# A change to a kernel

A Trainium2 kernel in Tile. Each change is traced through the code before it is run; then its result is given, and at the end why.

## The inputs

From the reference program:

~~~python
D_MODEL = 2048
BATCH = 1
SEQ = 256
DEPTH = 1
CHUNK = 64
Q_BLOCK = 128
MIX_WIDTH = D_MODEL
DIFF_HEADS = 4
DIFF_QK_DIM = 128
DIFF_V_DIM = 2 * DIFF_QK_DIM
DIFF_WIDTH = DIFF_HEADS * DIFF_V_DIM
GMLP_CHUNK = 128
GMLP_GROUPS = 8
GMLP_GROUP_DIM = 128
GMLP_WIDTH = GMLP_GROUPS * GMLP_GROUP_DIM
IN_DIM = 3 * DIFF_HEADS * 2 * DIFF_QK_DIM // 2 * 2 // 2 * 1 + 0
IN_DIM = 2 * (DIFF_HEADS * 2 * DIFF_QK_DIM) + DIFF_WIDTH + 2 * GMLP_WIDTH
NUM_BUCKETS = 32
MAX_DISTANCE = 128
FFN_HIDDEN = ((8 * D_MODEL // 3 + 255) // 256) * 256
PLE_DIM = 256
EPS = 1e-6
NEG_INF = -1e30
N_META = 16
POOL_WIDTH = D_MODEL
POOL_WINDOWS = (2, 4, 8, 16)
N_POOL_GROUPS = len(POOL_WINDOWS)
POOL_GROUP = POOL_WIDTH // N_POOL_GROUPS
CONV_WIDTH = D_MODEL
CONV_K = 3
N_BRANCHES = 2
FFN_HIDDEN_2 = ((8 * D_MODEL // 3 + 255) // 256) * 256
IN_PROJ_WIDTH = POOL_WIDTH + 3 * CONV_WIDTH + N_BRANCHES * D_MODEL
_drawn_inputs = setup_inputs
def setup_inputs(seed=0):
    out = dict(first_inputs(seed))
    for name, value in second_inputs(seed + 1).items():
        if name != "x":
            out[name + "_2"] = value
    return out
def setup_inputs(seed=0):
    import zlib
    import numpy as np
    out = dict(_drawn_inputs(seed))
    spreads = {}
    factors = {'lambda_k1': 2.957,
     'lambda_q2': 2.884,
     'gmlp_ln_b': 7.168,
     'norm_mix_g_2': 2.977,
     'b_gate_2': 8.0,
     'pool_scale_2': 30.933,
     'norm_ffn_g_2': 14.984,
     'norm_final_g_2': 7.719}
    for name, (base, spread) in spreads.items():
        noise = np.random.default_rng([zlib.crc32(name.encode()), seed]).standard_normal(out[name].shape)
        drawn = base * np.exp(spread * noise) if base else spread * noise
        out[name] = __import__('jax').numpy.asarray(drawn.astype(out[name].dtype))
    for name, factor in factors.items():
        out[name] = (out[name] * factor).astype(out[name].dtype)
    return out
~~~

## The kernel

This version passes the check below.

~~~python
import contextlib
import math
import numpy as np
import concourse.bass as bass
import concourse.tile as tile
from concourse import mybir
F32 = mybir.dt.float32
F32R = mybir.dt.float32r
I32 = mybir.dt.int32
AF = mybir.ActivationFunctionType
ALU = mybir.AluOpType
AX = mybir.AxisListType
P = 128
T = 256
D = 2048
KD = D // P
META = 16
TM = META + T
H = 4
HID = 5632
BLOCKS = (16, 16, 12)
EPS = 1e-6
NEG = -1e30
STEP = 1024
CHUNK = 2048
AHEAD = 3
RAW_BUFS = 4
COLS = {}
_n = 0
for _name, _w in (
    ("attn_g", 16), ("ffn_g", 16), ("fin_g", 16), ("mix_g2", 16), ("ffn_g2", 16),
    ("pool_s", 16), ("b_gate", 32), ("conv", 48), ("fin_g2", 16), ("subln", 2), ("lam", 4),
    ("ln_g", 8), ("ln_b", 8),
):
    COLS[_name] = (_n, _n + _w)
    _n += _w
NCOLS = _n
def plan():
    units = []
    def a(kind, w, c0, kt, k0=0, nc=256, **kw):
        units.append(dict(kind=kind, w=w, c0=c0, kt=kt, k0=k0, nc=nc, **kw))
    for j in range(2):
        a("v", "w_in", 2048 + 512 * j, 16, nc=512, j=j)
    for j in range(2):
        a("zg", "w_in", 4096 + 512 * j, 16, nc=512, j=j)
    for h in range(H):
        a("q", "w_in", 256 * h, 16, h=h)
        a("k", "w_in", 1024 + 256 * h, 16, h=h)
    for p in range(4):
        a("zu", "w_in", 3072 + 256 * p, 16, p=p)
    for p in range(8):
        a("out", "w_out", 256 * p, 16, p=p)
    t0 = 0
    for b, n in enumerate(BLOCKS):
        for p in range(n // 2):
            c = t0 * P + 256 * p
            a("w1", "ffn_w1", c, 16, p=p)
            a("w3", "ffn_w3", c, 16, p=p)
        for p in range(8):
            a("w2", "ffn_w2", 256 * p, n, k0=t0 * P, p=p, last=b == len(BLOCKS) - 1)
        t0 += n
    for p in range(8):
        a("up", "pl_w_up", 256 * p, 2, p=p)
        a("gate", "pl_w_gate", 256 * p, 16, p=p)
    for g in range(4):
        for q in range(2):
            a("u2", "w_in_2", 512 * g + 256 * q, 16, g=g, p=2 * g + q)
        for q in range(2):
            a("ga2", "w_in_2", 8192 + 512 * g + 256 * q, 16, p=2 * g + q)
        for q in range(2):
            a("pool2", "pool_w_2", 256 * q, 4, k0=512 * g, g=g, p=2 * g + q)
    for p in range(8):
        a("gc2", "w_in_2", 4096 + 256 * p, 16, p=p)
        a("v2", "w_in_2", 6144 + 256 * p, 16, p=p)
        a("gb2", "w_in_2", 2048 + 256 * p, 16, p=p)
    for p in range(8):
        a("gbr2", "w_in_2", 10240 + 256 * p, 16, p=p)
    for p in range(8):
        a("conv2", "conv_out_w_2", 256 * p, 16, p=p)
    for p in range(8):
        a("o2", "w_o_2", 256 * p, 16, p=p)
    t0 = 0
    for b, n in enumerate(BLOCKS):
        for p in range(n // 2):
            c = t0 * P + 256 * p
            a("w1b", "w_gate_up_2", c, 16, p=p)
            a("w3b", "w_gate_up_2", HID + c, 16, p=p)
        for p in range(8):
            a("w2b", "w_down_2", 256 * p, n, k0=t0 * P, p=p, last=b == len(BLOCKS) - 1)
        t0 += n
    steps = []
    for u in units:
        per = min(STEP // u["nc"], u["kt"])
        u["steps"] = u["kt"] // per
        for i in range(u["steps"]):
            steps.append(dict(u=u, i=i, kt=i * per, nk=per, size=per * u["nc"]))
    chunks = []
    for n, s in enumerate(steps):
        if n < 2 or not chunks or chunks[-1]["size"] + s["size"] > CHUNK or n == 2:
            off = chunks[-1]["off"] + P * chunks[-1]["size"] if chunks else 0
            chunks.append(dict(off=off, size=0))
        s["chunk"], s["at"] = len(chunks) - 1, chunks[-1]["size"]
        chunks[-1]["size"] += s["size"]
    return units, steps, chunks
def t5_buckets():
    rel = np.arange(-255, 128)
    n = np.abs(rel)
    edges = [8, 12, 16, 23, 32, 46, 64, 91]
    large = np.zeros_like(n) + 7
    for e in edges:
        large += n >= e
    return np.where(rel > 0, 16, 0) + np.where(n < 8, n, np.minimum(large, 15))
class Kernel:
    def __init__(self, tc, a, out):
        self.tc, self.nc, self.a, self.out = tc, tc.nc, a, out
        self.units, self.steps, self.chunks = plan()
    def col(self, name, i, n=1):
        o = COLS[name][0] + i
        return self.cols[:, o:o + n]
    def tmp(self, shape, tag, bufs=2, dt=F32):
        return self.tp.tile(shape, dt, tag=tag, name=tag, bufs=bufs)
    def misc(self):
        return self.pm.tile([P, 512], F32, tag="misc", name="misc", bufs=2)
    def rsqrt(self, m, out):
        v = self.nc.vector
        t = self.tmp([P, META], "ct", 1)[:, :m.shape[1]]
        v.tensor_scalar(t.bitcast(I32), m.bitcast(I32), 1, None, ALU.logical_shift_right)
        v.tensor_scalar(out.bitcast(I32), t.bitcast(I32), -1, 0x5F3759DF, ALU.mult, ALU.add)
        for _ in range(3):
            v.tensor_tensor(t, out, out, ALU.mult)
            v.scalar_tensor_tensor(t, t, -0.5, m, ALU.mult, ALU.mult)
            v.scalar_tensor_tensor(out, t, 1.5, out, ALU.add, ALU.mult)
    def few(self, name, n=2):
        return self.tmp([P, META], name, 2)[:, :n]
    def sums(self, parts):
        m = self.misc()
        for tt in range(2):
            for i, (x, w) in enumerate(parts):
                self.nc.tensor.matmul(m[:, 2 * tt:2 * tt + 2], x[:, tt * P:(tt + 1) * P], self.sel[:, w],
                                      start=i == 0, stop=i == len(parts) - 1)
        return m[:, 0:4].rearrange("p (t s) -> p s t", s=2)
    def root(self, m, scale):
        a, r = self.few("ca"), self.few("cr")
        self.nc.vector.tensor_scalar(a, m, scale, EPS, ALU.mult, ALU.add)
        self.rsqrt(a, r)
        return r
    def diagonal(self, r):
        d = self.tmp([P, 2, P], "dg", 2)
        for tt in range(2):
            self.nc.vector.tensor_scalar(d[:, tt], self.ident, r[:, tt:tt + 1], None, ALU.mult)
        return d
    def spread(self, d):
        m = self.misc()
        self.nc.tensor.matmul(m[:, :T].rearrange("p (a b) -> p a b", b=P), self.ones, d, start=True, stop=True)
        return m[:, :T]
    def norm_at(self, n, parts, scale, dst):
        w = {}
        def first():
            w["m"] = self.sums(parts())
        def second():
            w["r"] = self.root(w["m"][:, 0], scale)
            w["d"] = self.diagonal(w["r"])
        def third():
            self.nc.scalar.activation(dst, self.spread(w["d"]), AF.Copy)
        for i, fn in enumerate((first, second, third)):
            self.later(n + i, fn)
        return w
    def both(self, x, w=0):
        return [(x[:, 0], w), (x[:, 1], w)]
    def square_last(self):
        sq = self.tmp([P, 2, T], "sq")
        self.nc.scalar.activation(sq, self.h[7], AF.Square)
        return sq
    def bc(self, ap, n):
        return ap.unsqueeze(1).to_broadcast([P, n, ap.shape[-1]])
    def split(self, hi, lo, src):
        self.nc.scalar.activation(hi, src, AF.Copy)
        self.nc.vector.tensor_tensor(lo, src, hi.bitcast(F32), ALU.subtract)
    def split_scaled(self, hi, lo, src, g):
        self.nc.scalar.activation(hi, src, AF.Identity, scale=g)
        self.nc.vector.scalar_tensor_tensor(lo, src, g, hi.bitcast(F32), ALU.mult, ALU.subtract)
    def xs_mv(self, kt):
        return self.xs[kt // 2][:, kt % 2]
    def gs_mv(self, kt, a=META):
        return self.gs[kt // 2][:, kt % 2, :, a:]
    def gs_x(self, p):
        return self.gs[p][:, :, :, META:]
    def split_pair(self, d, src):
        self.split(d[:, :, 0], d[:, :, 1], src)
    def load(self, c):
        ch = self.chunks[c]
        t = self.wp.tile([P, CHUNK], F32, tag="raw", name="raw", bufs=RAW_BUFS)
        n = ch["size"]
        src = self.a["w"][ch["off"]:ch["off"] + P * n].rearrange("(p l) -> p l", l=n)
        self.nc.sync.dma_start(t[:, :n], src)
        self.raw[c] = t
    def split_step(self, n):
        s = self.steps[n]
        src = self.raw[s["chunk"]][:, s["at"]:s["at"] + s["size"]]
        hi = self.wp.tile([P, STEP], F32R, tag="hi", name="hi", bufs=AHEAD + 1)[:, :s["size"]]
        lo = self.wp.tile([P, STEP], F32R, tag="lo", name="lo", bufs=AHEAD + 1)[:, :s["size"]]
        self.split(hi, lo, src)
        s["hi"] = hi.rearrange("p (k c) -> p k c", c=s["u"]["nc"])
        s["lo"] = lo.rearrange("p (k c) -> p k c", c=s["u"]["nc"])
    def acc(self):
        return self.pa.tile([P, 2, 512], F32, tag="acc", name="acc", bufs=3)
    def mm(self, n):
        s = self.steps[n]
        u = s["u"]
        if s["i"] == 0:
            u["ps"] = self.acc()
        if u is self.units[-1]:
            u.setdefault("all", []).append(s)
            return
        ps, hi, lo = u["ps"], s["hi"], s["lo"]
        kind = u["kind"]
        matmul = self.nc.tensor.matmul
        for j in range(s["nk"]):
            kt = s["kt"] + j
            first, last = kt == 0, kt == u["kt"] - 1
            if kind in ("v", "zg"):
                for tt in range(2):
                    x = self.xs_mv(kt)
                    xh, xl = (x[:, i, tt * P:(tt + 1) * P] for i in range(2))
                    matmul(ps[:, tt, :], xh, hi[:, j, :], start=first, stop=False)
                    matmul(ps[:, tt, :], xh, lo[:, j, :], start=False, stop=False)
                    matmul(ps[:, tt, :], xl, hi[:, j, :], start=False, stop=last)
                continue
            for m in range(2):
                self.mm_one(u, s, j, m)
    def mm_one(self, u, s, j, m):
        kind, ps, hi, lo = u["kind"], u["ps"], s["hi"], s["lo"]
        matmul = self.nc.tensor.matmul
        kt = s["kt"] + j
        first, last = kt == 0, kt == u["kt"] - 1
        wh = hi[:, j, m * P:(m + 1) * P]
        wl = lo[:, j, m * P:(m + 1) * P]
        if kind in ("u2", "gc2", "v2"):
            a = 0 if kind == "u2" else META - 2
            x = self.gs_mv(kt, a)
            o = ps[:, m, 0:TM - a]
            matmul(o, wh, x[:, 0, :], start=first, stop=False)
            matmul(o, wh, x[:, 1, :], start=False, stop=False)
            matmul(o, wl, x[:, 0, :], start=False, stop=last)
            return
        x = self.src[kind](u, kt)
        matmul(ps[:, m, :], wh, x, start=first, stop=False)
        matmul(ps[:, m, T:], wl, x[:, 0, :], start=False, stop=last)
    def whole(self, ps, out):
        b = self.tmp([P, 2, T], "half")
        self.nc.scalar.activation(b, ps[:, :, T:], AF.Copy)
        self.nc.vector.tensor_tensor(out, ps[:, :, :T], b, ALU.add)
    def whole_r(self, ps, out, r):
        self.whole(ps, out)
        self.nc.vector.tensor_tensor(out, out, self.bc(r, 2), ALU.mult)
    def add_residual(self, ps, p):
        h = self.h[p]
        self.nc.vector.tensor_tensor(h, ps[:, :, :T], h, ALU.add)
        self.nc.vector.tensor_tensor(h, ps[:, :, T:], h, ALU.add)
    def squares(self, p, acc):
        h = self.h[p]
        if p == 0:
            self.nc.gpsimd.tensor_tensor(acc, h, h, ALU.mult)
        else:
            sq = self.tmp([P, 2, T], "sq")
            self.nc.gpsimd.tensor_tensor(sq, h, h, ALU.mult)
            self.nc.gpsimd.tensor_tensor(acc, acc, sq, ALU.add)
    def at(self, n, fn):
        self.hooks.setdefault(n, []).append(fn)
    def run(self):
        tc, nc = self.tc, self.nc
        with contextlib.ExitStack() as ctx:
            pool = lambda name, **kw: ctx.enter_context(tc.tile_pool(name=name, bufs=1, **kw))
            self.wp, self.cp, self.tp = pool("weights"), pool("const"), pool("temps")
            self.pa = pool("pacc", space=bass.MemoryType.PSUM)
            self.pm = pool("pmisc", space=bass.MemoryType.PSUM)
            ctx.enter_context(tc.manual_schedule())
            self.raw, self.hooks = {}, {}
            self.src = {}
            xs = lambda u, kt: self.xs_mv(kt)
            gs = lambda u, kt: self.gs_mv(kt)
            for k in ("q", "k", "zu", "w1", "w3", "gate", "conv2", "w1b", "w3b"):
                self.src[k] = xs
            for k in ("out", "w2", "ga2", "gb2", "gbr2", "o2", "w2b"):
                self.src[k] = gs
            self.src["up"] = lambda u, kt: self.pt[:, kt]
            self.src["pool2"] = lambda u, kt: self.xs_mv(4 * u["g"] + kt)
            self.block1 = tc.tile_pool(name="block1", bufs=1)
            self.b1 = self.block1.__enter__()
            self.prologue()
            loaded = 0
            n_steps = len(self.steps)
            for n in range(-AHEAD, n_steps):
                ahead = n + AHEAD
                if ahead < n_steps:
                    while loaded < len(self.chunks) and loaded < self.steps[ahead]["chunk"] + RAW_BUFS:
                        for fn in self.hooks.pop(("load", loaded), []):
                            fn()
                        self.load(loaded)
                        loaded += 1
                    for fn in self.hooks.pop(("split", ahead), []):
                        fn()
                    self.split_step(ahead)
                if n < 0:
                    continue
                self.n = n
                self.mm(n)
                for fn in self.hooks.pop(("mm", n), []):
                    fn()
                s = self.steps[n]
                if s["i"] == s["u"]["steps"] - 1:
                    getattr(self, "ev_" + s["u"]["kind"])(s["u"])
                for fn in self.hooks.pop(n, []):
                    fn()
            assert not self.hooks, list(self.hooks)
            self.block2.__exit__(None, None, None)
    def later(self, steps, fn):
        if steps:
            self.at(self.n + steps, fn)
        else:
            fn()
    def prologue(self):
        nc, a = self.nc, self.a
        cp, b1 = self.cp, self.b1
        self.cols = cp.tile([P, NCOLS], F32, name="cols")
        self.ones = cp.tile([P, P], F32, name="ones")
        self.xs = [cp.tile([P, 2, 2, T], F32R, name=f"xs{i}") for i in range(8)]
        self.gs = [cp.tile([P, 2, 2, TM], F32R, name=f"gs{i}") for i in range(8)]
        hs = [cp.tile([P, 4, T], F32, name=f"h{i}") for i in range(4)]
        self.h = [hs[i // 2][:, 2 * (i % 2):2 * (i % 2) + 2] for i in range(8)]
        self.r = cp.tile([P, TM], F32, name="r")
        self.r1 = cp.tile([P, T], F32, name="r1")
        self.acc1 = cp.tile([P, 2, T], F32, name="acc1")
        self.acc2 = cp.tile([P, 2, T], F32, name="acc2")
        self.gg = cp.tile([P, KD], F32, name="gg")
        self.gf2 = cp.tile([P, KD], F32, name="gf2")
        self.rtok = cp.tile([P, 2], F32, name="rtok")
        self.ident = cp.tile([P, P], F32, name="ident")
        self.sel = cp.tile([P, 4, 2], F32, name="sel")
        self.v = b1.tile([P, 2, 1024], F32, name="v")
        self.vn = b1.tile([P, 2, 1024], F32, name="vn")
        self.bias = b1.tile([P, H, T], F32, name="bias")
        self.wst = b1.tile([P, 8, P], F32, name="wst")
        self.bsb = b1.tile([P, 8, P], F32, name="bsb")
        self.rwb = b1.tile([P, 8, P], F32, name="rwb")
        self.subg = b1.tile([P, 2], F32, name="subg")
        self.nlam = b1.tile([P, 1], F32, name="nlam")
        nc.vector.memset(self.ones, 1.0)
        nc.vector.memset(self.sel, 1.0)
        nc.vector.memset(self.sel[:, 0, 1:2], 0.0)
        nc.vector.memset(self.sel[:, 1, 0:1], 0.0)
        nc.scalar.dma_start(self.cols, a["cols"])
        nc.scalar.activation(self.nlam, self.ones[:, 0:1], AF.Copy)
        x = a["x"].rearrange("p (k t) -> p k t", t=T)
        def load_x(p):
            nc.sync.dma_start(self.h[p], x[:, 2 * p:2 * p + 2])
        def prep_x(p):
            self.split_h(self.xs[p], p, self.col("attn_g", 2 * p, 2))
            self.squares(p, self.acc1)
        for p in range(8):
            self.at(("load", (p + 2) // 2 if p > 1 else p), lambda p=p: load_x(p))
            self.at(("split", p), lambda p=p: prep_x(p))
        def norm_x():
            w = self.norm_at(0, lambda: self.both(self.acc1), 1.0 / D, self.r[:, META:])
            self.later(1, lambda: nc.vector.tensor_copy(self.rtok, w["r"]))
        self.at(7, lambda: self.later(1, norm_x))
        def consts1():
            nc.scalar.dma_start(self.wst, a["wst"].rearrange("p (g i) -> p g i", i=P))
            nc.scalar.dma_start(self.bsb, a["bs"].partition_broadcast(P).rearrange("p (g i) -> p g i", i=P))
        self.at(2, lambda: nc.scalar.dma_start(self.ident, a["cst"][:, 0:P]))
        self.at(8, consts1)
        self.at(12, self.consts2)
        self.at(15, self.lam)
        self.at(16, self.bias1)
        self.at(20, self.gate_rows)
        self.at(24, self.meta)
    def consts2(self):
        nc, a = self.nc, self.a
        b1 = self.b1
        self.jm = b1.tile([P, P], F32, name="jm")
        self.oh = b1.tile([P, 384], F32, tag="at", name="oh")[:32]
        self.rb = b1.tile([32, H], F32, name="rb")
        mt = b1.tile([P, 2, T], F32, tag="o", name="mt")
        self.mt, self.msq = (mt[:, i].rearrange("p (k t) -> p k t", t=META) for i in range(2))
        nc.scalar.dma_start(self.rb, a["rel"])
        nc.scalar.dma_start(self.oh, a["onehot"])
        nc.scalar.dma_start(self.jm, a["cst"][:, P:2 * P])
        nc.scalar.dma_start(self.mt, a["meta"].rearrange("p (k t) -> p k t", t=META))
    def lam(self):
        nc, b1 = self.nc, self.b1
        pr = b1.tile([P, 2], F32, name="lam")
        nc.vector.tensor_tensor(pr, self.col("lam", 0, 2), self.col("lam", 2, 2), ALU.mult)
        m = self.misc()
        nc.tensor.matmul(m[:, 0:2], self.ones, pr, start=True, stop=True)
        e = b1.tile([P, 2], F32, name="lame")
        nc.scalar.activation(e, m[:, 0:2], AF.Exp)
        init = 0.8 - 0.6 * math.exp(-0.0)
        nc.vector.scalar_tensor_tensor(self.nlam, e[:, 1:2], init, e[:, 0:1], ALU.subtract, ALU.subtract)
        nc.vector.tensor_scalar(self.subg, self.col("subln", 0, 2), 1.0 - init, None, ALU.mult)
        nc.vector.tensor_tensor(self.gg, self.col("fin_g", 0, KD), self.col("mix_g2", 0, KD), ALU.mult)
        nc.vector.tensor_tensor(self.gf2, self.col("fin_g", 0, KD), self.col("fin_g", 0, KD), ALU.mult)
        nc.vector.tensor_copy(self.sel[:, 2:4, 1], self.gf2[:, KD - 2:])
    def bias1(self):
        nc = self.nc
        m = self.misc()
        nc.tensor.matmul(m[:H, :384], self.rb, self.oh, start=True, stop=True)
        t = self.b1.tile([P, 384], F32, tag="att", name="tb")[:H]
        nc.scalar.activation(t, m[:H, :384], AF.Copy)
        d = self.a["scratch"]
        nc.scalar.dma_start(d, t)
        mh = self.b1.tile([P, H, T], F32, tag="qk", name="mh")
        src = bass.AP(tensor=d.tensor, offset=d.offset, ap=[[1, P], [384, H], [1, T]])
        nc.scalar.dma_start(mh, src)
        def rest():
            for i in range(2):
                m = self.misc()
                mv = m.rearrange("p (h k) -> p h k", k=T)
                nc.tensor.matmul(mv, self.jm, mh[:, 2 * i:2 * i + 2], start=True, stop=True)
                nc.scalar.activation(self.bias[:, 2 * i:2 * i + 2], mv, AF.Copy)
            nc.vector.memset(self.bias[0:64, :, 192:T], NEG)
        self.later(4, rest)
    def gate_rows(self):
        self.nc.vector.memset(self.wst[64:P, :, 0:64], 0.0)
        for i in range(2):
            m = self.misc()
            mv = m.rearrange("p (g i) -> p g i", i=P)
            self.nc.tensor.matmul(mv, self.ones, self.wst[:, 4 * i:4 * i + 4], start=True, stop=True)
            for g in range(4 * i, 4 * i + 4):
                self.nc.vector.scalar_tensor_tensor(self.rwb[:, g], mv[:, g - 4 * i], self.col("ln_b", g), self.bsb[:, g],
                                                    ALU.mult, ALU.add)
    def meta(self):
        nc = self.nc
        mt, sq = self.mt, self.msq
        nc.gpsimd.tensor_tensor(sq, mt, mt, ALU.mult)
        s = self.b1.tile([P, META], F32, name="ms")
        nc.vector.tensor_reduce(s, sq.rearrange("p k t -> p t k"), AX.X, ALU.add)
        m = self.misc()
        nc.tensor.matmul(m[:, :META], self.ones, s, start=True, stop=True)
        a = self.few("ca", META)
        nc.vector.tensor_scalar(a, m[:, :META], 1.0 / D, EPS, ALU.mult, ALU.add)
        self.rsqrt(a, self.r[:, :META])
        g = self.col("mix_g2", 0, KD)
        nc.vector.tensor_tensor(sq, mt, g.unsqueeze(2).to_broadcast([P, KD, META]), ALU.mult)
        for i in range(8):
            d = self.gs[i][:, :, :, :META]
            s = sq[:, 2 * i:2 * i + 2]
            nc.gpsimd.tensor_copy(d[:, :, 0], s)
            nc.gpsimd.tensor_tensor(d[:, :, 1], s, d[:, :, 0].bitcast(F32), ALU.subtract)
    def ev_v(self, u):
        def out():
            for tt in range(2):
                self.nc.scalar.activation(self.v[:, tt, 512 * u["j"]:512 * u["j"] + 512], u["ps"][:, tt], AF.Copy,
                                          scale=self.rtok[:, tt:tt + 1])
        if u["j"] == 0:
            self.later(3, out)
        else:
            out()
    def ev_zg(self, u):
        nc, j = self.nc, u["j"]
        if j == 0:
            self.st = [self.b1.tile([P, 2, 6], F32, name=f"st{tt}") for tt in range(2)]
        for tt in range(2):
            g = self.vn[:, tt, 512 * j:512 * j + 512]
            nc.scalar.activation(g, u["ps"][:, tt], AF.Gelu_apprx_tanh, scale=self.rtok[:, tt:tt + 1])
            nc.vector.bn_stats(self.st[tt][:, j], g)
        if j == 0:
            return
        mv = self.b1.tile([P, 2, 2], F32, name="mv")
        for tt in range(2):
            nc.vector.bn_aggr(mv[:, tt], self.st[tt].rearrange("p a b -> p (a b)"))
        r = self.root(mv[:, :, 1], 1.0)
        for tt in range(2):
            t = self.vn[:, tt]
            nc.vector.tensor_scalar(t, t, mv[:, tt, 0:1], r[:, tt:tt + 1], ALU.subtract, ALU.mult)
    def whole_pool(self, ps, out):
        self.whole(ps, out)
        self.nc.gpsimd.tensor_tensor(out, out, self.bc(self.r[:, META:], 2), ALU.mult)
    def ev_q(self, u):
        self.qk = self.b1.tile([P, 4, T], F32, tag="qk", name="qk")
        self.whole_pool(u["ps"], self.qk[:, 0:2])
    def ev_k(self, u):
        qk, h = self.qk, u["h"]
        self.whole_pool(u["ps"], qk[:, 2:4])
        self.attention(qk, h)
    def attention(self, qk, h):
        nc = self.nc
        v, s, t = nc.vector, nc.scalar, nc.tensor
        b1 = self.b1
        q, k = qk[:, 0:2], qk[:, 2:4]
        parts = ((0, P), (P, 384))
        w = {}
        def scores():
            s0 = self.misc()[:, :2 * P].rearrange("p (m k) -> p m k", k=P)
            s1 = self.misc().rearrange("p (m k) -> p m k", k=T)
            for m in range(2):
                t.matmul(s0[:, m], q[:, m, :P], k[:, m, :P], start=True, stop=True)
            for m in range(2):
                t.matmul(s1[:, m], q[:, m, P:], k[:, m], start=True, stop=True)
            w["s"] = s0, s1
        def softmax():
            lg = w["lg"] = b1.tile([P, 2, 384], F32, tag="lg", name="lg")
            mx, sm = (b1.tile([P, 4], F32, tag=g, name=g) for g in ("mx", "sm"))
            w["sm"] = sm
            b = self.bias[:, h]
            for i, (a, e) in enumerate(parts):
                v.scalar_tensor_tensor(lg[:, :, a:e], w["s"][i], P ** -0.5, self.bc(b[:, P:] if i == 0 else b, 2),
                                       ALU.mult, ALU.add)
                v.tensor_reduce(mx[:, 2 * i:2 * i + 2], lg[:, :, a:e], AX.X, ALU.max)
            v.tensor_scalar(mx, mx, -1.0, None, ALU.mult)
            for i, (a, e) in enumerate(parts):
                for m in range(2):
                    c = slice(2 * i + m, 2 * i + m + 1)
                    s.activation(lg[:, m, a:e], lg[:, m, a:e], AF.Exp, bias=mx[:, c], accum_out=sm[:, c])
        def mix():
            lg, sm = w["lg"], w["sm"]
            v.reciprocal(sm, sm)
            at = w["at"] = b1.tile([P, 384], F32, tag="at", name="at")
            for i, (a, e) in enumerate(parts):
                s0, s1 = (sm[:, 2 * i + m:2 * i + m + 1] for m in range(2))
                v.tensor_scalar(s1, s1, self.nlam, None, ALU.mult)
                v.tensor_scalar(at[:, a:e], lg[:, 0, a:e], s0, None, ALU.mult)
                v.scalar_tensor_tensor(at[:, a:e], lg[:, 1, a:e], s1, at[:, a:e], ALU.mult, ALU.add)
        def turn():
            m = w["t"] = self.misc()
            for i in range(3):
                t.transpose(m[:, i * P:(i + 1) * P], w["at"][:, i * P:(i + 1) * P], self.ident)
        def turned():
            w["att"] = b1.tile([P, 384], F32, tag="att", name="att")
            s.activation(w["att"], w["t"][:, :384], AF.Copy)
        def values():
            m = w["v"] = self.misc().rearrange("p (e t) -> p e t", t=T)
            for e in range(2):
                c = slice(256 * h + P * e, 256 * h + P * (e + 1))
                t.matmul(m[:, e], self.v[:, 0, c], w["att"][:, :T], start=True, stop=False)
                t.matmul(m[:, e, P:], self.v[:, 1, c], w["att"][:, T:], start=False, stop=True)
        def squares():
            w["o"] = b1.tile([P, 2, T], F32, tag="o", name="o")
            w["sq"] = self.tmp([P, 2, T], "sq")
            s.activation(w["sq"], w["v"], AF.Square)
            for e in range(2):
                s.activation(w["o"][:, e], w["v"][:, e], AF.Identity, scale=self.subg[:, e:e + 1])
            w["r"] = b1.tile([P, T], F32, tag="ro", name="ro")
            self.norm_at(2, lambda: self.both(w["sq"]), 0.5 / P, w["r"])
        def scale():
            nc.gpsimd.tensor_tensor(w["o"], w["o"], self.bc(w["r"], 2), ALU.mult)
        def part():
            self.split_pair(self.gs_x(h), w["o"])
        for n, fn in ((2, scores), (3, softmax), (4, mix), (6, turn), (7, turned), (8, values), (9, squares),
                      (14, scale), (16, part)):
            self.later(n, fn)
    def ev_zu(self, u):
        nc, p = self.nc, u["p"]
        v = nc.vector
        m = self.misc().rearrange("p (g t) -> p g t", t=T)
        for g in range(2):
            for tt in range(2):
                gg = 2 * p + g
                nc.tensor.matmul(m[:, g, tt * P:(tt + 1) * P], self.vn[:, tt, gg * P:(gg + 1) * P], self.wst[:, gg],
                                 start=True, stop=True)
        z = self.tmp([P, 2, T], "e1")
        self.whole_r(u["ps"], z, self.r[:, META:])
        nc.scalar.activation(z, z, AF.Gelu_apprx_tanh)
        def gate():
            st = self.tmp([P, 2, T], "e2")
            for g in range(2):
                gg = 2 * p + g
                v.scalar_tensor_tensor(st[:, g].rearrange("p (n i) -> p n i", i=P),
                                       m[:, g].rearrange("p (n i) -> p n i", i=P), self.col("ln_g", gg),
                                       self.bc(self.rwb[:, gg], 2), ALU.mult, ALU.add)
            v.tensor_tensor(z, z, st, ALU.mult)
            self.split_pair(self.gs_x(4 + p), z)
        self.later(1, gate)
    def ev_out(self, u):
        p = u["p"]
        self.opened(u, "ffn_g")
        if p == 7:
            self.block1.__exit__(None, None, None)
            self.block2 = self.tc.tile_pool(name="block2", bufs=1)
            self.b2 = self.block2.__enter__()
            self.pt = self.b2.tile([P, 2, 2, T], F32R, name="pt")
            self.ga = self.b2.tile([P, KD, T], F32, name="ga")
            self.gb = self.b2.tile([P, KD, T], F32, name="gb")
            self.later(20, self.load_p)
    def opened(self, u, g):
        p = u["p"]
        self.add_residual(u["ps"], p)
        if p == 7:
            sq = self.square_last()
            self.norm_at(1, lambda: self.both(self.acc1) + self.both(sq), 1.0 / D, self.r1)
        else:
            self.squares(p, self.acc1)
        self.split_h(self.xs[p], p, self.col(g, 2 * p, 2))
    def split_h(self, d, p, g):
        for k in range(2):
            self.split_scaled(d[:, k, 0], d[:, k, 1], self.h[p][:, k], g[:, k:k + 1])
    def load_p(self):
        pf = self.b2.tile([P, 2, TM], F32, tag="u", name="pf", bufs=2)[:, :, :T]
        self.nc.scalar.dma_start(pf, self.a["p"].rearrange("p (k t) -> p k t", t=T))
        self.later(8, lambda: self.split_pair(self.pt, pf))
    def ev_w1(self, u):
        t = self.tmp([P, 2, T], "e1")
        self.whole_r(u["ps"], t, self.r1)
        self.sl = self.tmp([P, 2, T], "e2")
        self.nc.scalar.activation(self.sl, t, AF.Silu)
    def ev_w3(self, u):
        nc, sl = self.nc, self.sl
        nc.gpsimd.tensor_tensor(sl, sl, self.bc(self.r1, 2), ALU.mult)
        t = self.tmp([P, 2, T], "e1")
        self.whole(u["ps"], t)
        nc.vector.tensor_tensor(t, t, sl, ALU.mult)
        self.split_pair(self.gs_x(u["p"]), t)
    def ev_w2(self, u):
        p = u["p"]
        self.add_residual(u["ps"], p)
        if u["last"]:
            self.split_pair(self.xs[p], self.h[p])
    def ev_up(self, u):
        self.upt = self.b2.tile([P, 2, TM], F32, tag=f"w{u['p'] % 2}", name="up")[:, :, :T]
        self.whole(u["ps"], self.upt)
    def ev_gate(self, u):
        nc, p = self.nc, u["p"]
        h = self.h[p]
        t = self.tmp([P, 2, T], "e1")
        self.whole(u["ps"], t)
        nc.scalar.activation(t, t, AF.Sigmoid)
        nc.vector.tensor_tensor(t, t, self.upt, ALU.mult)
        nc.vector.tensor_tensor(h, h, t, ALU.add)
        if p == 7:
            self.norms2(self.square_last())
        self.split_h(self.gs_x(p), p, self.gg[:, 2 * p:2 * p + 2])
        if p == 7:
            return
        sq = self.acc1 if p == 0 else self.tmp([P, 2, T], "sq")
        nc.gpsimd.tensor_tensor(sq, h, h, ALU.mult)
        if p:
            nc.gpsimd.tensor_tensor(self.acc1, self.acc1, sq, ALU.add)
        def weigh():
            for k in range(2):
                c = self.gf2[:, 2 * p + k:2 * p + k + 1]
                if p == 0:
                    nc.vector.tensor_scalar(self.acc2[:, k], sq[:, k], c, None, ALU.mult)
                else:
                    nc.vector.scalar_tensor_tensor(self.acc2[:, k], sq[:, k], c, self.acc2[:, k], ALU.mult, ALU.add)
        if p:
            self.later(2, weigh)
        else:
            weigh()
    def norms2(self, sq):
        v, w = self.nc.vector, {}
        def first():
            w["m"] = self.sums(self.both(self.acc1, 0) + self.both(self.acc2, 1) + [(sq[:, 0], 2), (sq[:, 1], 3)])
        def second():
            a, r = self.few("ca", 4), self.few("cr", 4)
            v.tensor_scalar(a[:, 0:2], w["m"][:, 0], 1.0 / D, EPS, ALU.mult, ALU.add)
            v.tensor_scalar(a[:, 2:4], a[:, 0:2], EPS, None, ALU.mult)
            v.scalar_tensor_tensor(a[:, 2:4], w["m"][:, 1], 1.0 / D, a[:, 2:4], ALU.mult, ALU.add)
            self.rsqrt(a, r)
            w["d"] = [self.diagonal(r[:, 2 * i:2 * i + 2]) for i in (1, 0)]
        def third():
            for d, r in zip(w["d"], (self.r[:, META:], self.r1)):
                self.nc.scalar.activation(r, self.spread(d), AF.Copy)
        for i, fn in enumerate((first, second, third)):
            self.later(2 + i, fn)
        def residual(p):
            for k in range(2):
                h = self.h[p][:, k]
                v.scalar_tensor_tensor(h, h, self.col("fin_g", 2 * p + k), self.r1, ALU.mult, ALU.mult)
        for p in range(8):
            self.later(6 + 3 * p, lambda p=p: residual(p))
    def ev_u2(self, u):
        self.later(2 if u["p"] == 0 else 0, lambda: self.pool_sums(u))
    def pool_sums(self, u):
        nc, p, g = self.nc, u["p"], u["g"]
        s = self.b2.tile([P, 2, TM], F32, tag="u", name="u", bufs=2)
        nc.vector.tensor_tensor(s, u["ps"][:, :, :TM], self.bc(self.r, 2), ALU.mult)
        cur, lo = s, 0
        for i in range(g + 1):
            d = 1 << i
            lo += d
            new = self.b2.tile([P, 2, TM], F32, tag=f"w{i % 2}", name=f"w{i % 2}", bufs=1)
            a = META if i == g else lo
            nc.gpsimd.tensor_tensor(new[:, :, a:], cur[:, :, a:], cur[:, :, a - d:TM - d], ALU.add)
            cur = new
        def finish():
            t = self.tmp([P, 2, T], "e1")
            nc.vector.scalar_tensor_tensor(t, cur[:, :, META:], 1.0 / (1 << (g + 1)), s[:, :, META:],
                                           ALU.mult, ALU.subtract)
            self.split_pair(self.xs[p], t)
        self.later(3, finish)
    def gates(self, u, dst, c0):
        p = u["p"]
        t = self.tmp([P, 2, T], "e1")
        self.whole_r(u["ps"], t, self.r[:, META:])
        for k in range(2):
            self.nc.scalar.activation(dst[:, 2 * p + k], t[:, k], AF.Sigmoid, bias=self.col("b_gate", c0 + 2 * p + k))
    def ev_ga2(self, u):
        self.gates(u, self.ga, 0)
    def ev_gbr2(self, u):
        self.gates(u, self.gb, KD)
    def ev_pool2(self, u):
        p = u["p"]
        t = self.tmp([P, 2, T], "e1")
        self.whole(u["ps"], t)
        for k in range(2):
            g = self.ga[:, 2 * p + k]
            self.nc.vector.scalar_tensor_tensor(g, t[:, k], self.col("pool_s", 2 * p + k), g, ALU.mult, ALU.mult)
    def ev_gc2(self, u):
        self.gc = self.b2.tile([P, 2, TM], F32, tag="u", name="gc", bufs=2)[:, :, META - 2:]
        self.nc.vector.tensor_tensor(self.gc, u["ps"][:, :, :T + 2], self.bc(self.r[:, META - 2:], 2), ALU.mult)
    def ev_v2(self, u):
        nc, p, c = self.nc, u["p"], self.gc
        nc.gpsimd.tensor_tensor(c, c, self.bc(self.r[:, META - 2:], 2), ALU.mult)
        nc.vector.tensor_tensor(c, u["ps"][:, :, :T + 2], c, ALU.mult)
        y = self.y = self.tmp([P, 2, T], "e2")
        for k in range(2):
            w = [self.col("conv", 16 * i + 2 * p + k) for i in range(3)]
            nc.scalar.activation(y[:, k], c[:, k, 0:T], AF.Identity, scale=w[0])
            for i in (1, 2):
                nc.vector.scalar_tensor_tensor(y[:, k], c[:, k, i:i + T], w[i], y[:, k], ALU.mult, ALU.add)
        nc.gpsimd.tensor_tensor(y, y, self.bc(self.r[:, META:], 2), ALU.mult)
    def ev_gb2(self, u):
        t = self.tmp([P, 2, T], "e1")
        self.whole(u["ps"], t)
        self.nc.vector.tensor_tensor(t, t, self.y, ALU.mult)
        self.split_pair(self.xs[u["p"]], t)
    def ev_conv2(self, u):
        p, v = u["p"], self.nc.vector
        t = self.tmp([P, 2, T], "e1")
        self.whole(u["ps"], t)
        v.tensor_tensor(t, t, self.gb[:, 2 * p:2 * p + 2], ALU.mult)
        v.tensor_tensor(t, t, self.ga[:, 2 * p:2 * p + 2], ALU.add)
        self.split_pair(self.gs_x(p), t)
    def ev_o2(self, u):
        self.opened(u, "ffn_g2")
    ev_w1b, ev_w3b = ev_w1, ev_w3
    def ev_w2b(self, u):
        p = u["p"]
        if u is self.units[-1]:
            self.finish(u)
            return
        self.add_residual(u["ps"], p)
        if not u["last"]:
            return
        self.squares(p, self.acc1)
        if p < 7:
            self.later(2, lambda: self.scale_out(p))
    def finish(self, u):
        nc, p = self.nc, u["p"]
        h, ps = self.h[p], u["ps"]
        m = self.misc()[:, :T]
        m = [self.misc()[:, :2] for _ in range(2)]
        def total(x, **kw):
            for tt in range(2):
                nc.tensor.matmul(m[tt], x[:, tt * P:(tt + 1) * P], self.sel[:, 0], **kw)
        sq = []
        for k in range(2):
            for s in u["all"]:
                for j in range(s["nk"]):
                    self.mm_one(u, s, j, k)
            if k == 0:
                total(self.acc1[:, 0], start=True, stop=False)
                total(self.acc1[:, 1], start=False, stop=False)
            nc.vector.tensor_tensor(h[:, k], ps[:, k, :T], h[:, k], ALU.add)
            nc.vector.tensor_tensor(h[:, k], ps[:, k, T:], h[:, k], ALU.add)
            sq.append(self.tmp([P, 2, T], "sq")[:, 0])
            nc.scalar.activation(sq[k], h[:, k], AF.Square)
        for k in range(2):
            total(sq[k], start=False, stop=k == 1)
        a, r = self.few("ca"), self.few("cr")
        for tt in range(2):
            nc.vector.tensor_scalar(a[:, tt:tt + 1], m[tt][:, 0:1], 1.0 / D, EPS, ALU.mult, ALU.add)
        self.rsqrt(a, r)
        self.scale_out(p)
        m = self.spread(self.diagonal(r))
        out = self.out.rearrange("p (k t) -> p k t", t=T)
        for p in range(8):
            h = self.h[p]
            nc.vector.tensor_tensor(h, h, self.bc(m, 2), ALU.mult)
            (nc.sync if p % 2 else nc.scalar).dma_start(out[:, 2 * p:2 * p + 2], h)
    def scale_out(self, p):
        for k in range(2):
            h = self.h[p][:, k]
            self.nc.scalar.activation(h, h, AF.Identity, scale=self.col("fin_g2", 2 * p + k))
def feature_major(x):
    t, f = x.shape
    return np.ascontiguousarray(x.T.reshape(f // P, P, t).transpose(1, 0, 2)).reshape(P, -1)
def columns(*vectors):
    return np.concatenate([v.reshape(-1, P).T for v in vectors], axis=1)
def kernel(**inputs):
    import concourse.bacc as bacc
    from concourse.bass_utils import run_bass_kernel_spmd
    i = {n: np.asarray(v) for n, v in inputs.items()}
    flat = {n: i[n].reshape(-1, i[n].shape[-1]) for n in i}
    _, steps, _ = plan()
    chunks = {}
    for s in steps:
        u, k0 = s["u"], (s["u"]["k0"] + s["kt"] * P)
        w = flat[u["w"]][k0:k0 + s["nk"] * P, u["c0"]:u["c0"] + u["nc"]]
        w = w.reshape(s["nk"], P, u["nc"]).transpose(1, 0, 2).reshape(P, -1)
        chunks.setdefault(s["chunk"], []).append(w)
    w = np.concatenate([np.concatenate(chunks[c], axis=1).ravel() for c in sorted(chunks)])
    eye = np.eye(P, dtype=np.float32)
    onehot = np.zeros((32, 384), np.float32)
    buckets = t5_buckets()
    onehot[buckets, np.arange(len(buckets))] = 1.0
    arrays = {
        "w": w,
        "cols": columns(*(i[n] for n in (
            "attn_norm_g", "ffn_norm_g", "final_norm_g", "norm_mix_g_2", "norm_ffn_g_2", "pool_scale_2", "b_gate_2",
            "conv_w_2", "norm_final_g_2", "subln_g", "lambda_q1", "lambda_q2", "lambda_k1", "lambda_k2",
            "gmlp_ln_g", "gmlp_ln_b"))),
        "x": feature_major(i["x"][0]),
        "p": feature_major(i["p"][0, 0]),
        "meta": feature_major(i["meta_tokens_2"]),
        "wst": np.ascontiguousarray(i["gmlp_ws"][0].transpose(2, 0, 1)).reshape(P, -1),
        "bs": i["gmlp_b"].reshape(-1),
        "cst": np.concatenate([eye, eye[::-1]], axis=1),
        "onehot": onehot,
        "rel": i["rel_bias"],
    }
    nc = bacc.Bacc("TRN2", target_bir_lowering=False, num_devices=1, dynamic_dma_scratch_size=1024)
    args, feed = {}, {}
    for n, v in arrays.items():
        feed["in_" + n] = np.ascontiguousarray(v)
        args[n] = nc.dram_tensor("in_" + n, v.shape, mybir.dt.from_np(v.dtype), kind="ExternalInput").ap()
    out = nc.dram_tensor("out", (P, KD * T), F32, kind="ExternalOutput").ap()
    with tile.TileContext(nc) as tc:
        with tc.tile_pool(name="dram", bufs=1, space=bass.MemoryType.DRAM) as dp:
            args["scratch"] = dp.tile([H, 384], F32, name="scratch")
            Kernel(tc, args, out).run()
    r = run_bass_kernel_spmd(nc, [feed], core_ids=[0])
    o = r.results[0]["out"].reshape(P, KD, T).transpose(2, 1, 0)
    return np.ascontiguousarray(o).reshape(1, T, D)
~~~

## The check

Each version is built for the chip and then run in the instruction-level simulator with its race detector on. The run must end, and the outputs must be finite and agree with the reference within bounds. A version can fail by a data race, a semaphore race, a deadlock, NaN or inf, wrong values, a read of memory that it has not written, or a refusal by the build. The simulator fills memory that was never written with NaN and refuses most reads of bytes that still belong to an earlier tile. Tile gives a tile its slot at its first write; tiles of one tag take their slots in the order in which the code first writes them, while other ready work may be reordered; a deadlock over slots is found when the kernel is built.

## Change 1, to the kernel above

~~~diff
--- before.py
+++ after.py
@@ -153,7 +153,7 @@
         m = self.misc()
         self.nc.tensor.matmul(m[:, :T].rearrange("p (a b) -> p a b", b=P), self.ones, d, start=True, stop=True)
         return m[:, :T]
-    def norm_at(self, n, parts, scale, dst):
+    def norm_at(self, steps, parts, scale, dst):
         w = {}
         def first():
             w["m"] = self.sums(parts())
@@ -161,9 +161,11 @@
             w["r"] = self.root(w["m"][:, 0], scale)
             w["d"] = self.diagonal(w["r"])
         def third():
-            self.nc.scalar.activation(dst, self.spread(w["d"]), AF.Copy)
-        for i, fn in enumerate((first, second, third)):
-            self.later(n + i, fn)
+            w["s"] = self.spread(w["d"])
+        def fourth():
+            self.nc.scalar.activation(dst, w["s"], AF.Copy)
+        for n, fn in zip(steps, (first, second, third, fourth)):
+            self.later(n, fn, fn is second or (fn is fourth and n > steps[2]))
         return w
     def both(self, x, w=0):
         return [(x[:, 0], w), (x[:, 1], w)]
@@ -265,8 +267,9 @@
             sq = self.tmp([P, 2, T], "sq")
             self.nc.gpsimd.tensor_tensor(sq, h, h, ALU.mult)
             self.nc.gpsimd.tensor_tensor(acc, acc, sq, ALU.add)
-    def at(self, n, fn):
-        self.hooks.setdefault(n, []).append(fn)
+    def at(self, n, fn, first=False):
+        fns = self.hooks.setdefault(n, [])
+        fns.insert(0 if first else len(fns), fn)
     def run(self):
         tc, nc = self.tc, self.nc
         with contextlib.ExitStack() as ctx:
@@ -314,9 +317,9 @@
                     fn()
             assert not self.hooks, list(self.hooks)
             self.block2.__exit__(None, None, None)
-    def later(self, steps, fn):
+    def later(self, steps, fn, first=False):
         if steps:
-            self.at(self.n + steps, fn)
+            self.at(self.n + steps, fn, first)
         else:
             fn()
     def prologue(self):
@@ -361,7 +364,7 @@
             self.at(("load", (p + 2) // 2 if p > 1 else p), lambda p=p: load_x(p))
             self.at(("split", p), lambda p=p: prep_x(p))
         def norm_x():
-            w = self.norm_at(0, lambda: self.both(self.acc1), 1.0 / D, self.r[:, META:])
+            w = self.norm_at((0, 1, 2, 3), lambda: self.both(self.acc1), 1.0 / D, self.r[:, META:])
             self.later(1, lambda: nc.vector.tensor_copy(self.rtok, w["r"]))
         self.at(7, lambda: self.later(1, norm_x))
         def consts1():
@@ -500,13 +503,15 @@
         def softmax():
             lg = w["lg"] = b1.tile([P, 2, 384], F32, tag="lg", name="lg")
             mx, sm = (b1.tile([P, 4], F32, tag=g, name=g) for g in ("mx", "sm"))
-            w["sm"] = sm
+            w["mx"], w["sm"] = mx, sm
             b = self.bias[:, h]
             for i, (a, e) in enumerate(parts):
                 v.scalar_tensor_tensor(lg[:, :, a:e], w["s"][i], P ** -0.5, self.bc(b[:, P:] if i == 0 else b, 2),
                                        ALU.mult, ALU.add)
                 v.tensor_reduce(mx[:, 2 * i:2 * i + 2], lg[:, :, a:e], AX.X, ALU.max)
             v.tensor_scalar(mx, mx, -1.0, None, ALU.mult)
+        def exps():
+            lg, mx, sm = w["lg"], w["mx"], w["sm"]
             for i, (a, e) in enumerate(parts):
                 for m in range(2):
                     c = slice(2 * i + m, 2 * i + m + 1)
@@ -540,14 +545,15 @@
             for e in range(2):
                 s.activation(w["o"][:, e], w["v"][:, e], AF.Identity, scale=self.subg[:, e:e + 1])
             w["r"] = b1.tile([P, T], F32, tag="ro", name="ro")
-            self.norm_at(2, lambda: self.both(w["sq"]), 0.5 / P, w["r"])
+            self.norm_at((3, 5, 6, 7) if h < H - 1 else (2, 3, 4, 5), lambda: self.both(w["sq"]), 0.5 / P, w["r"])
         def scale():
             nc.gpsimd.tensor_tensor(w["o"], w["o"], self.bc(w["r"], 2), ALU.mult)
         def part():
             self.split_pair(self.gs_x(h), w["o"])
-        for n, fn in ((2, scores), (3, softmax), (4, mix), (6, turn), (7, turned), (8, values), (9, squares),
-                      (14, scale), (16, part)):
-            self.later(n, fn)
+        end = 2 if h < H - 1 else 0
+        for n, fn in ((2, scores), (3, softmax), (4, exps), (5, mix), (6, turn), (7, turned), (8, values),
+                      (9, squares), (14 + end, scale), (16 + end, part)):
+            self.later(n, fn, fn in (softmax, turned, squares))
     def ev_zu(self, u):
         nc, p = self.nc, u["p"]
         v = nc.vector
@@ -569,7 +575,7 @@
                                        self.bc(self.rwb[:, gg], 2), ALU.mult, ALU.add)
             v.tensor_tensor(z, z, st, ALU.mult)
             self.split_pair(self.gs_x(4 + p), z)
-        self.later(1, gate)
+        self.later(1, gate, True)
     def ev_out(self, u):
         p = u["p"]
         self.opened(u, "ffn_g")
@@ -586,7 +592,7 @@
         self.add_residual(u["ps"], p)
         if p == 7:
             sq = self.square_last()
-            self.norm_at(1, lambda: self.both(self.acc1) + self.both(sq), 1.0 / D, self.r1)
+            self.norm_at((1, 2, 3, 3), lambda: self.both(self.acc1) + self.both(sq), 1.0 / D, self.r1)
         else:
             self.squares(p, self.acc1)
         self.split_h(self.xs[p], p, self.col(g, 2 * p, 2))
~~~

### Trace

1. Hunks in diff order.
 - `norm_at`: takes four offsets; the spread matmul (`third`) and its ACT copy (`fourth`) are separate hooks. Touches tag "misc" (PSUM, 2 slots).
 - `at`/`later`: a `first` flag inserts a hook at index 0 of its step.
 - `norm_x`: offsets (0, 1, 2, 3); touches `r`, `rtok`.
 - `softmax`: the Exp part moves into `exps`; touches lg, mx, sm.
 - `squares`: the norm uses (3, 5, 6, 7) for heads 0 to 2 and (2, 3, 4, 5) for head 3; touches sq, ro, misc.
 - hook table: exps at 4, mix at 5; scale and part move to 16 and 18 for heads 0 to 2. Touches tag "o", `gs`.
 - `gate` goes first in its step; `opened` uses (1, 2, 3, 3).

2. Step numbers. A q or k unit has nc=256 and kt=16, so `per = min(STEP // u["nc"], u["kt"])` = 4 and it has 4 steps. A head takes 8. With K the last k step of head h, the next head has K' = K+8. Within a step the order is mm, ev, then hooks.

3. Do more than two misc tiles live at once? For head h, the values tile is written at K+8 and read at K+9. The next head's scores take two at K+10, read at K+11. Sums are written at K+12 and read at K+14. The next turn writes one at K+14, read at K+15. Spread is written at K+15 and read at K+16, where `fourth` sits before the next `values`. No step needs three: closed.

4. Is the join with `ev_zu` safe for misc? Let K be head 3's. Head 2's sums come at K+4 after the zu tile, making two; `gate`, first at K+5, reads zu's. `second` runs at K+6 and `turn` takes the other. Spread at K+7 plus the zu tile at K+8 is two; `fourth`, first in K+8, reads spread before `values` writes. At K+9 gate and squares read both. Head 3's own sums at K+11 and the zu tile at K+12 make two, then `second` reads sums at K+12; gate reads at K+13 before spread; `fourth` is at K+14. Closed.

5. Does `scale` read `w["r"]` after its writer? For heads 0 to 2 `fourth` lands at K+9+7 = K+16, and scale is at K+16. `scale` was registered at K, `fourth` later, but 7 > 6 makes the flag true, so `fns.insert(0 ...)` puts it ahead. For head 3, 9+5 = 14, also with 5 > 4. Closed by that insertion.

6. Are lg, mx, sm, at and att whole for their readers? `w["mx"], w["sm"] = mx, sm` is set in softmax at K+3, `exps` reads at K+4 and writes sm by `accum_out`, `mix` reads at K+5, `turn` reads `at` at K+6, `turned` writes att at K+7. The next lg is written at K+11. Each one-slot tag is free by then. `first` hooks are chosen by `fn in (softmax, turned, squares)`, plain function comparison. Closed.

7. Other norms. `norm_x` runs at step 8: sums 8, root 9, spread 10, copy 11. The `rtok` copy is at 9 after `second`, which was inserted at 0. `self.r` is first needed by q far later. In `opened` the copy shares step 3 with the spread and is appended behind it, as `fn is fourth and n > steps[2]` is false. `ev_w1` reads `r1` at step 4. Closed.

8. Tag "o". `w["o"] = b1.tile([P, 2, T], F32, tag="o", name="o")` names no bufs, and `self.block1 = tc.tile_pool(name="block1", bufs=1)` gives one slot. Head h writes it at K+9, `scale` rewrites it at K+16, `part` reads it at 16+2 = K+18. The next head's `squares` runs at K+8+9 = K+17 and makes the first write of a new "o": `s.activation(w["o"][:, e], w["v"][:, e], AF.Identity, ...)`. Before the change `part` was at K+16, one step ahead of that write. Now it is one step behind. What happens to the new write?

9. The new write needs the slot, and the slot is released only after all accessors of the old tile. One of those is `self.split_pair(self.gs_x(h), w["o"])`, which calls `split`: `self.nc.scalar.activation(hi, src, AF.Copy)`, then a VectorE subtract. So ACT's write at K+17 waits for an ACT read that the code emits after it, at K+18. The Trainium skill (PSUM page) says ScalarE's queue is strict FIFO, so if emitted order is kept the later activation can never pass the waiting one: a cycle on one engine.

10. Could the read be hoisted? `ctx.enter_context(tc.manual_schedule())` covers this code, and its lines are not printed. A scheduler that placed the ready copy of `part` before the blocked write would break the cycle. The hooks and the careful `first` flags suggest that the written order is kept, at least per engine.

11. Does the unchanged code hold such a wait? In `pool_sums`, p=0 is delayed by 2 and its `finish` by 3, at E+5; p=1 writes w0 at E+4 with `bufs=1`. There GpSimd waits for a VectorE read emitted later, but the two are on different engines and VectorE's read needs nothing from the blocked write. It is a wait without a cycle, so it shows that a slot may wait for a later line, but not that one engine's work is reordered. The "o" case differs because writer and reader share ACT.

12. Does it hit every time? Heads 0, 1 and 2 each have the late `part` and a following `squares`; h=0 meets it first, at K+17 of head 0. The other effects are safe: head 2's `part` at K2+18 lies eight steps before the first out matmul, and `sq` and ro are read before reuse.

13. Weighing. Misc slots, hook order and norm data close. The single slot of "o" does not: the new tile's first ACT write precedes the old tile's last ACT read. With order kept per engine this is a slot deadlock found at build. The remaining chance of a pass rests on the scheduler moving `part` ahead, which the printed lines do not show. The forecast is a deadlock.

Verdict before the run: it deadlocks (chance of passing: 27 in 100).

### Result

The version deadlocked.

~~~text
DeadlockException: Deadlock detected!
Tile o_1568 (needed by I-1571, InstActivation from kernel.py::546) is waiting for a slot of tag 'o' (without tag= or offset=, a tile's tag is its name) of pool 'block1' (bufs=1); all of that tag's slots are held by o_1319.
Tile raw_1632 (needed by I-1633, InstDMACopy from kernel.py::197) is waiting for a slot of tag 'raw' (without tag= or offset=, a tile's tag is its name) of pool 'weights' (bufs=4); all of that tag's slots are held by raw_1381, raw_1446, raw_1514, raw_1574.
Tile misc_1599 (needed by I-1602, InstMatmult from kernel.py::501) is waiting for a slot of tag 'misc' (without tag= or offset=, a tile's tag is its name) of pool 'pmisc' (bufs=2); all of that tag's slots are held by misc_1542, misc_1598.
If the tiles on a line above must be live at the same time, raise bufs= for their tag or give some of them another tag.
  line 833, in kernel: with tile.TileContext(nc) as tc:
~~~

## Trying a fix

Steps 8 and 9 found it: o_1568, first written by I-1571 at line 546 in head 1's squares at K+17, needs the only slot of 'o', which head 0's o_1319 keeps until part at K+18. The blocked ACT queue leaves the misc and raw waits behind it.

~~~diff
--- before.py
+++ after.py
@@ -553,5 +553,5 @@
         end = 2 if h < H - 1 else 0
         for n, fn in ((2, scores), (3, softmax), (4, exps), (5, mix), (6, turn), (7, turned), (8, values),
-                      (9, squares), (14 + end, scale), (16 + end, part)):
+                      (9, squares), (14 + end, scale), (16, part)):
             self.later(n, fn, fn in (softmax, turned, squares))
     def ev_zu(self, u):
~~~

For heads 0 to 2 part now runs at K+16, behind fourth and scale in the same step and before the next squares at K+17, so ACT reads the old o before it writes the new one. Head 3 keeps its order. No tile or byte is added. ACT waits for GpSimd's scale, which depends only on earlier copies. A second fault in the misc order would be the remaining risk; a recount of its two slots finds none. Chance of passing: 91 in 100.

The patched version passed the check.

The run confirms that moving `part` back to K+16 is enough; the patched version was not run on a chip. The patch cures the fault for the check. It gives up, for heads 0 to 2, the two-step gap between `scale` and `part`, so ScalarE's copy is emitted directly behind the GpSimd multiply it reads. The other regrouped hooks passed together with it and were not tested one by one.

## Why change 1 failed

The deciding rule is Tile's release rule: a slot is freed only after all accessors of its tile. ScalarE's queue is strict FIFO, as the Trainium skill's PSUM page states, and with the written order kept at build the write waits for a read behind it on the same engine: a cycle. Before the change, `(16, part)` stood for all heads, one step ahead of the next head's first write of "o" at K+17.

On a chip. The build stops while the instructions are being ordered, so no program exists and nothing reaches a chip.

The trace in hindsight. The forecast was right, and steps 8 and 9 decided it.

One false count, in step 12: 'lies eight steps before the first out matmul'. K3 = K2+8 and the four zu units take 16 steps, so out starts at K2+25, seven steps after K2+18. The conclusion there is unharmed.

Step 10 left open whether the scheduler, whose lines are not printed, would move the copy of `part` ahead; the result settles that it did not. Step 13 kept that doubt in its weighing. The patched version passed with `part` one step ahead of the next write.

To carry over. When a hook that last reads a tile is moved later in a software-pipelined loop, count the slots of its tag: with N slots, compare its step with the first write of the N-th tile of that tag after it. If the read is emitted after that write, no other slot of that tag can come free for the write, and the order is kept, there is a cycle when both run on one engine, or when the read depends, through other engines too, on work behind the blocked write; otherwise it is only a wait.
